# A change to a kernel

A Trainium2 kernel in raw Bass. Each change is traced through the code before it is run; then its result is given, and at the end why.

## The inputs

From the reference program:

~~~python
D_MODEL = 2048
BATCH = 1
SEQ = 256
DEPTH = 2
N_MIXERS = 2
EPS = 1e-6
CHUNK = 128
GMLP_WIDTH = D_MODEL
GMLP_GROUP = 128
GMLP_GROUPS = GMLP_WIDTH // GMLP_GROUP
HEAD_DIM = 128
HEADS_PER_GROUP = D_MODEL // 256
DILATION_CONFIGS = ((128, 1), (512, 4), (2048, 16))
N_DIL = len(DILATION_CONFIGS)
ATTN_WIDTH = HEADS_PER_GROUP * HEAD_DIM
QKV_WIDTH = 3 * N_DIL * ATTN_WIDTH
ROT_DIM = HEAD_DIM // 4
ROPE_THETA = 500000.0
FFN_DIM = 5632
CONV_WIDTH = 3
kernel_name = "hybrid_gmlp_dilated_attn_convffn"
_drawn_inputs = setup_inputs
def setup_inputs(seed: int = 0) -> dict:
    key = jax.random.key(seed)
    ks = jax.random.split(key, 24)
    n_a = (DEPTH + 1) // 2
    n_b = DEPTH // 2
    f32 = jnp.float32
    def dense(k, shape, fan_in):
        return jax.random.normal(k, shape, f32) * (fan_in ** -0.5)
    def gain(k, shape):
        return 1.0 + 0.02 * jax.random.normal(k, shape, f32)
    return {
        "x": jax.random.normal(ks[0], (BATCH, SEQ, D_MODEL), f32),
        "a_ln": gain(ks[1], (n_a, D_MODEL)),
        "a_w_in": dense(ks[2], (n_a, D_MODEL, 2 * GMLP_WIDTH), D_MODEL),
        "a_sgu_ln_g": gain(ks[3], (n_a, GMLP_WIDTH)),
        "a_sgu_ln_b": 0.02 * jax.random.normal(ks[4], (n_a, GMLP_WIDTH), f32),
        "a_w_s": dense(ks[5], (n_a, GMLP_GROUPS, CHUNK, CHUNK), CHUNK),
        "a_b_s": gain(ks[6], (n_a, GMLP_GROUPS, CHUNK)),
        "a_w_out": dense(ks[7], (n_a, GMLP_WIDTH, D_MODEL), GMLP_WIDTH),
        "b_ln": gain(ks[8], (n_b, D_MODEL)),
        "b_w_qkv": dense(ks[9], (n_b, D_MODEL, QKV_WIDTH), D_MODEL),
        "b_w_o": dense(ks[10], (n_b, ATTN_WIDTH, D_MODEL), ATTN_WIDTH),
        "ffn_ln": gain(ks[11], (DEPTH, D_MODEL)),
        "ffn_w_gate": dense(ks[12], (DEPTH, D_MODEL, FFN_DIM), D_MODEL),
        "ffn_w_up": dense(ks[13], (DEPTH, D_MODEL, FFN_DIM), D_MODEL),
        "ffn_conv_w": dense(ks[14], (DEPTH, CONV_WIDTH, FFN_DIM), CONV_WIDTH),
        "ffn_conv_b": 0.02 * jax.random.normal(ks[15], (DEPTH, FFN_DIM), f32),
        "ffn_w_down": dense(ks[16], (DEPTH, FFN_DIM, D_MODEL), FFN_DIM),
        "final_ln": gain(ks[17], (D_MODEL,)),
    }
def setup_inputs(seed=0):
    import zlib
    import numpy as np
    out = dict(_drawn_inputs(seed))
    spreads = {}
    factors = {'a_ln': 3.035,
     'a_sgu_ln_g': 7.091,
     'a_sgu_ln_b': 6.998,
     'a_b_s': 4.583,
     'b_ln': 8.0,
     'ffn_ln': 3.277,
     'ffn_conv_b': 4.669,
     'final_ln': 2.82}
    for name, (base, spread) in spreads.items():
        noise = np.random.default_rng([zlib.crc32(name.encode()), seed]).standard_normal(out[name].shape)
        drawn = base * np.exp(spread * noise) if base else spread * noise
        out[name] = __import__('jax').numpy.asarray(drawn.astype(out[name].dtype))
    for name, factor in factors.items():
        out[name] = (out[name] * factor).astype(out[name].dtype)
    return out
~~~

## The kernel

This version passes the check below. Parts that the changes do not touch are left out, as marked.

~~~python
from contextlib import ExitStack
import numpy as np
import concourse.bass as bass
from concourse import mybir
F32 = mybir.dt.float32
F32R = mybir.dt.float32r
BF16 = mybir.dt.bfloat16
ACT = mybir.ActivationFunctionType
ALU = mybir.AluOpType
AX_X = mybir.AxisListType.X
P = 128
S = 256
D = 2048
KT = D // P
FFN = 5632
FB = FFN // P
HEADS = 8
GROUPS = 3
E = 128
CHUNK = 128
EPS = 1e-6
ROT = E // 4
HALF = ROT // 2
# ... lines 24 to 26 left out
UT = 8
RING = 4
AHEAD = 2
UC = UT * P
U_V = 0
U_U = U_V + KT * KT // UT
U_AO = U_U + KT * KT // UT
# ... lines 34 to 41 stand in the diff
P_U = 0
P_AO = P_U + KT // 2
# ... lines 44 to 50 stand in the diff
X_LOADS = KT // 2
SQUARED_AT = {6: (0, 1), 7: (2,), 8: (3, 4), 9: (5,), 10: (6, 7)}
COLS = 4 * P
BLOCKS = D // COLS
BLOCK_UNITS = KT * 4 // UT
SKEW = 32
LINE = 256
LAST_UNITS = FB * 4 // UT
ENDING = RING
FIRST = 4 * KT // UT
FIRST_KT = UT // 2
# ... lines 62 to 67 left out
ADDED_QKV = 2 * (KT // 2)
ADDED_F1 = 3 * (KT // 2)
GAINS = {1: C_FLN, 2: C_BLN, 3: C_FLN + KT}
NORM_PAIRS = KT // 2
# ... lines 72 to 81 left out
SC = 2 * Q0
def by_parity(ap):
    return ap.rearrange("p (i r) -> p r i", r=2)
def parities(ap):
    return ap.rearrange("p (r i) -> p r i", r=2)
def trunk(nc, w_stream, x_t, gain_d, vecs_d, ln_row, ws_t, bs_row, mask_d, rope_d, fin_row, out):
    with ExitStack() as ctx:
        def sb(name, shape, dt=F32):
            return ctx.enter_context(nc.sbuf_tensor(name, shape, dt))
        def sem(name):
            return ctx.enter_context(nc.semaphore(name))
# ... lines 93 to 102 left out
        X = nc.alloc_sbuf_tensor_at("X", [P, KT, 2 * S], F32R, offset=x_at)
# ... lines 104 to 106 left out
        tok_std = sb("tok_std", [P, 2])
        tok_rinv = sb("tok_rinv", [P, 2])
# ... lines 109 to 115 left out
        rinv = sb("rinv", [P, S])
        std = sb("std", [P, S])
        ssum = sb("ssum", [P, 2 * S])
        sq = sb("sq", [P, 2, S])
        mean_w = sb("mean_w", [P, P])
        eps = sb("eps", [P, 1])
        hc = sb("hc", [P, 2, S])
        tsum = sb("tsum", [P, 2, S])
# ... lines 124 to 127 left out
        ident = sb("ident", [P, P])
# ... lines 129 to 133 left out
        def place(name, at, shape, dt=F32):
            assert at + int(np.prod(shape[1:])) * 4 <= arena_bytes
            return nc.alloc_sbuf_tensor_at(name, shape, dt, offset=arena_at + at)
        hid = [place("hid0", 0, [P, FB, 2 * S], F32R), place("hid1", LINE - SKEW, [P, FB, 2 * S], F32R)]
        BLK = S * 4
        V = place("V", 0, [P, 2, D])
        U = place("U", KT * BLK, [P, KT, S])
        GX = place("GX", 2 * KT * BLK, [P, KT, 2 * S], F32R)
        at = 4 * KT * BLK
# ... lines 143 to 146 left out
        ln_bias = place("ln_bias", 3 * KT * BLK + D * 4, [P, D])
        warm_r = place("warm_r", 2 * KT * BLK, [P, 2 * S], F32R)
        warm_b = place("warm_b", 2 * KT * BLK + 2 * BLK, [P, 2 * S], BF16)
        OX = place("OX", 0, [P, HEADS, 2 * S], F32R)
# ... lines 151 to 162 stand in the diff
        at += 3 * SC * 4
        nmax = place("nmax", at, [P, 2])
        rsum = place("rsum", at + 32, [P, 2])
        rrec = place("rrec", at + 64, [P, 2])
        Z = nc.alloc_sbuf_tensor_at("Z", [P, 2, D], F32, offset=x_at)
        y_junk = nc.alloc_sbuf_tensor_at("y_junk", [P, 2, COLS], F32, offset=x_at + 2 * D * 4)
        fin_gain = nc.alloc_sbuf_tensor_at("fin_gain", [P, D], F32, offset=x_at + 3 * D * 4)
        acc = [ctx.enter_context(nc.psum_tensor(f"acc{i}", [P, 2, 2 * S], F32)) for i in range(2)]
        sc_ps = ctx.enter_context(nc.psum_tensor("sc_ps", [P, 3, 512], F32))
# ... lines 172 to 178 stand in the diff
        raw_half = sem("raw_half")
        hi_half = sem("hi_half")
# ... lines 181 to 192 left out
        units_done = sem("units_done")
# ... lines 194 to 197 left out
        hcopied = sem("hcopied")
        pair_summed = sem("pair_summed")
        half_added = sem("half_added")
        pair_taken = sem("pair_taken")
# ... lines 202 to 206 left out
        ss_added = sem("ss_added")
        ms_ready = sem("ms_ready")
# ... lines 209 to 215 stand in the diff
        v_summed = sem("v_summed")
        v_shift_ready = sem("v_shift_ready")
# ... lines 218 to 235 left out
        swapped = sem("swapped")
        rope_sin = sem("rope_sin")
# ... lines 238 to 245 stand in the diff
        exped = sem("exped")
        rsum_inv = sem("rsum_inv")
        normed = sem("normed")
        p_turned = sem("p_turned")
        pt_ready = sem("pt_ready")
        attended = sem("attended")
        o_hi = sem("o_hi")
        o_ready = sem("o_ready")
# ... lines 254 to 268 left out
        def by_tile(ap):
            return ap.rearrange("p (a b) -> p a b", a=4)
# ... lines 271 to 277 stand in the diff
        def mixed_of(g):
            return V[:, :, P * g:P * (g + 1)]
        def mixed_pair(j):
            return V[:, :, 2 * P * j:2 * P * (j + 1)].rearrange("p n (g t) -> p g n t", g=2)
        def over(ap, n):
            return ap[:, None, :].broadcast_to([P, n, S])
        block = ctx.enter_context(nc.Block())
        @block.sync
        def _(sp):
            def load(u, q, slot):
                sp.dma_start(raw[slot][:, :], w_stream[u, :, :]).then_inc(raw_landed[slot], 16)
# ... lines 289 to 363 left out
        def _(act):
            def split_step(first, s, rounds=0):
                c = first + s + AHEAD
                slot, q = c % RING, rounds + c // RING
                act.wait_ge(raw_landed[slot], 16 * q + 16)
                wait_pos(act, units_done, RING * rounds + (c + 1 - RING))
                nc.scalar.activation(placed(w_hi, slot, c), raw[slot][:, :], ACT.Copy).then_inc(hi_ready, 1)
# ... lines 371 to 387 left out
            def rms(n):
                act.wait_ge(ms_ready, n + 1)
                act.wait_ge(cleared, 4)
                nc.scalar.activation(std[:, :], misc[:, 0:S], ACT.Sqrt, bias=eps[:, :]).then_inc(rms_ready, 1)
# ... lines 392 to 435 left out
            def ffn_evac(layer, pair, j, stage, s, done):
# ... lines 437 to 441 left out
                if stage == 1:
                    act.wait_ge(pair_taken, taken)
                    settled()
                    nc.scalar.activation(conv[:, :], gu[:, 0, 2:S + 2], ACT.Identity,
                                         bias=vecs[:, one(cv + 3 * FB + j)],
                                         scale=vecs[:, one(cv + 2 * FB + j)]).then_inc(tap2, 1)
# ... lines 448 to 454 left out
            def ffn(layer, u0, p0, ud, pd):
                if layer == 0:
                    rms(1)
                else:
                    for s in range(4, 12):
# ... lines 460 to 462 left out
                        for c, stage in DEEP_STAGES.get(s, ()):
                            if stage == 0:
                                wait_pos(act, pair_summed, p0 + c)
# ... lines 466 to 473 left out
                with act.Fori(2 * layer, FB // 2) as i:
                    for s in range(4, 12):
                        c = s // 4 - 1
                        split_step(u0, s, rounds=2 * i)
# ... lines 478 to 488 stand in the diff
                for s in range(4, BLOCKS * LAST_UNITS):
                    if U_D1 + s + AHEAD < UNITS:
                        split_step(U_D1, s)
                    if s % LAST_UNITS < 2 and s >= LAST_UNITS:
                        y_square(s // LAST_UNITS - 1, s % LAST_UNITS)
                nc.scalar.activation(tsum[:, 0, 0:1], eps[:, :], ACT.Sqrt).then_inc(rms_ready, 1)
# ... lines 495 to 499 left out
            nc.scalar.activation(std[:, 0:1], eps[:, :], ACT.Copy).then_inc(rms_ready, 1)
            act.wait_ge(gain_landed, 16)
            def x_high(kt):
                act.wait_ge(x_landed[kt // 2], 16)
                nc.scalar.activation(X[:, kt, 0:S], h[:, kt, :], ACT.Copy, scale=gain[:, kt:kt + 1]).then_inc(x_hi, 1)
            x_high(0)
            act.wait_ge(raw_half, 16)
            nc.scalar.activation(placed(w_hi, 0, 0, 0, UC // 2), raw[0][:, 0:UC // 2], ACT.Copy).then_inc(hi_half, 1)
            x_high(1)
            act.wait_ge(raw_landed[0], 16)
            nc.scalar.activation(placed(w_hi, 0, 0, UC // 2, UC), raw[0][:, UC // 2:UC], ACT.Copy).then_inc(hi_ready, 1)
# ... lines 511 to 514 left out
            for s in range(X_LOADS - AHEAD, BLOCKS * BLOCK_UNITS + 4):
                split_step(U_V, s)
                for i in SQUARED_AT.get(s, ()):
                    wait_pos(act, ss_added, i - 1)
# ... lines 519 to 525 stand in the diff
                    v_evac(0, 0)
                    v_evac(0, 1)
# ... lines 528 to 532 left out
            for k in range(4, KT * KT // UT + 4):
# ... lines 534 to 543 left out
                for jg in range(NORM_PAIRS):
                    if k == gx_step(jg):
                        act.wait_ge(gated, jg + 1)
                        act.wait_ge(v_normed, 2 * BLOCKS)
                        nc.scalar.activation(GX[:, pair_of(jg), 0:S], U[:, pair_of(jg), :], ACT.Copy).then_inc(gx_hi, 1)
# ... lines 549 to 552 left out
            with act.Fori(1, KT // 4) as i:
                for s in range(4, 12):
                    c = s // 4 - 1
                    split_step(U_AO, s, rounds=2 * i)
# ... lines 557 to 570 stand in the diff
                    wait_pos(act, roped, gi)
                    nc.scalar.activation(swap[0:HALF, :, :], QK[par][2 * HALF:3 * HALF, m, :, :], ACT.Copy)\
# ... lines 573 to 583 stand in the diff
                    nc.scalar.activation(sm[:, a:b], sm[:, a:b], ACT.Exp, bias=nmax[:, t:t + 1],
                                         accum_out=rsum[:, t:t + 1]).then_inc(exped, 1)
            def p_turn(h_):
                act.wait_ge(p_turned, h_ + 1)
                for a, b, c in score_parts:
                    nc.scalar.activation(pt[:, a:b], sc_flat[:, c:c + b - a], ACT.Copy).then_inc(pt_ready, 1)
            def head_out(h_):
# ... lines 591 to 627 stand in the diff
                    c = s // 2 - 1
                    split_step(U_WO, s, rounds=i)
                    if s % 2:
                        residual(3, P_WO + 2 * i + c, 2 * i + c)
# ... lines 632 to 636 left out
        def _(dve):
            def split_step(first, s, rounds=0):
                c = first + s + AHEAD
                slot = c % RING
                dve.wait_ge(hi_ready, RING * rounds + c + 1)
                nc.vector.tensor_tensor(placed(w_lo, slot, c), raw[slot][:, :], placed(w_hi, slot, c), ALU.subtract)\
                    .then_inc(lo_ready, 1)
            def sum_pair(pair, s, added):
                dve.wait_ge(hcopied, pair + 1 - added)
                nc.vector.tensor_tensor(tsum[:, :, :], hc[:, :, :], acc[s][:, :, S:2 * S], ALU.add)\
                    .then_inc(pair_summed, 1)
            def inverse_rms(n):
                dve.wait_ge(rms_ready, n + 2)
                to, source = rinv[:, :], std[:, :]
                if n == 2:
                    to, source = parities(to), by_parity(source)
                nc.vector.reciprocal(to, source).then_inc(rinv_ready, 1)
                dve.wait_ge(rinv_ready, n + 1)
            def x_low(n, pr):
                for b in range(2):
                    dve.wait_ge(x_hi, KT * n + 2 * pr + b + 1)
                    to, source, high = X[:, 2 * pr + b, S:2 * S], h[:, 2 * pr + b, :], X[:, 2 * pr + b, 0:S]
# ... lines 659 to 698 left out
            def ffn(layer, u0, p0, ud, pd):
# ... lines 700 to 708 left out
                with dve.Fori(layer, FB // 2) as i:
                    for s in range(4, 12):
                        c = s // 4 - 1
                        split_step(u0, s, rounds=2 * i)
# ... lines 713 to 724 stand in the diff
                if c < BLOCKS - 1 or t:
                    dve.wait_ge(units_done, U_D1 + LAST_UNITS * (c + 1))
                else:
                    dve.wait_ge(first_half_done, 1)
                dve.wait_ge(h_turned, NORM_PAIRS)
                nc.vector.tensor_tensor(turned_h(t, c), by_tile(acc[c % 2][:, t, :]), turned_h(t, c), ALU.add)\
                    .then_inc(y_added, 1)
            def y_gain(c, t):
                dve.wait_ge(fin_landed, 16)
                dve.wait_ge(y_added, 2 * c + t + 1)
                nc.vector.tensor_tensor(by_tile(Z[:, t, COLS * c:COLS * (c + 1)]), turned_h(t, c),
                                        by_tile(fin_gain[:, COLS * c:COLS * (c + 1)]), ALU.mult).then_inc(y_gained, 1)
            def y_out(t):
                dve.wait_ge(fin_rms[t], 1)
                nc.vector.reciprocal(fin_rinv[:, t:t + 1], fin_std[:, t:t + 1]).then_inc(fin_rinv_ready[t], 1)
                dve.wait_ge(fin_rinv_ready[t], 1)
                c = BLOCKS - 1
                nc.vector.scalar_tensor_tensor(by_tile(Z[:, t, COLS * c:COLS * (c + 1)]), turned_h(t, c),
                                               fin_rinv[:, t:t + 1], by_tile(fin_gain[:, COLS * c:COLS * (c + 1)]),
                                               ALU.mult, ALU.mult).then_inc(y_out_dve[t], 1)
# ... lines 745 to 821 left out
            for k in range(4, KT * KT // UT + 4):
# ... lines 823 to 837 left out
                if k == 8:
                    dve.wait_ge(v_std_ready, 1)
                    nc.vector.reciprocal(v_rinv[:, :], v_std[:, :]).then_inc(v_rinv_ready, 1)
# ... lines 841 to 854 left out
            with dve.Fori(1, KT // 4) as i:
                for s in range(4, 12):
                    c = s // 4 - 1
                    split_step(U_AO, s, rounds=2 * i)
                    if s % 4 == 0:
# ... lines 860 to 876 stand in the diff
                    dve.wait_ge(swapped, 2 * gi + 2)
                    nc.vector.tensor_tensor(swap[0:rows, :, :], swap[0:rows, :, :],
                                            rope[0:rows, 1, None, :].broadcast_to([rows, 2, S]), ALU.mult)\
                        .then_inc(rope_sin, 1)
                    nc.vector.tensor_tensor(QK[par][0:rows, m, :, :], QK[par][0:rows, m, :, :],
                                            rope[0:rows, 0, None, :].broadcast_to([rows, 2, S]), ALU.mult)\
                        .then_inc(rope_cos, 1)
                    dve.wait_ge(rope_sin, gi + 1)
                    dve.wait_ge(rope_cos, gi + 1)
                    nc.vector.tensor_tensor(QK[par][0:rows, m, :, :], QK[par][0:rows, m, :, :], swap[0:rows, :, :],
                                            ALU.add).then_inc(roped, 1)
            def mask_scores(h_):
                dve.wait_ge(mask_landed, 16)
                dve.wait_ge(scored, h_ + 1)
                for a, b, c in score_parts:
                    nc.vector.scalar_tensor_tensor(sm[:, a:b], sc_flat[:, c:c + b - a], float(E) ** -0.5, mask[:, a:b],
                                                   ALU.mult, ALU.add).then_inc(masked, 1)
                for t, (a, b, _) in enumerate(score_parts):
                    dve.wait_ge(masked, 2 * h_ + t + 1)
                    nc.vector.reduce_max(nmax[:, t:t + 1], sm[:, a:b], AX_X, negate=True).then_inc(maxed, 1)
            def normalize(h_):
                dve.wait_ge(exped, 2 * h_ + 2)
                nc.vector.reciprocal(rrec[:, :], rsum[:, :]).then_inc(rsum_inv, 1)
                dve.wait_ge(rsum_inv, h_ + 1)
                for t, (a, b, _) in enumerate(score_parts):
                    nc.vector.tensor_scalar(sm[:, a:b], sm[:, a:b], rrec[:, t:t + 1], None, ALU.mult)\
                        .then_inc(normed, 1)
            def head_out(h_):
# ... lines 905 to 934 stand in the diff
                for s in range(2, 6):
                    c = s // 2 - 1
                    if s % 2 == 0:
                        residual(3, P_WO + 2 * i + c, 2 * i + c, c, U_WO + 4 * i + 2 * (c + 1))
# ... lines 939 to 946 left out
        def _(pe):
            def multiply(u, slot, tiles, needs=None):
                pe.wait_ge(lo_ready, u + 1)
                for n, (bank, moving, kt, first, last) in enumerate(tiles):
                    if needs:
                        needs(kt)
                    hi = w_hi[slot][:, n * P:(n + 1) * P]
                    lo = w_lo[slot][:, n * P:(n + 1) * P]
                    nc.tensor.matmul(bank, hi, moving[:, kt, :], start=first, stop=False)
                    op = nc.tensor.matmul(bank[:, S:2 * S], lo, moving[:, kt, 0:S], start=False, stop=last)
                op.then_inc(units_done, 1)
            def tiles_of(pair_set, moving, k_tiles, n):
                at = [n * UT + t for t in range(UT)]
                return [(acc[pair_set][:, a // k_tiles, :], moving, a % k_tiles, a % k_tiles == 0,
                         a % k_tiles == k_tiles - 1) for a in at]
            def token_unit(u, slot, pair_set, moving, k0, k_tiles, needs=None, half=None):
                if half is None:
                    pe.wait_ge(lo_ready, u + 1)
                for j in range(2):
                    if half is not None:
                        pe.wait_ge((lo_half, lo_ready)[j], 1)
                    kt = k0 + j
                    if needs:
                        needs(kt)
                    hi, lo = (placed(w, slot, u, COLS * j, COLS * (j + 1)) for w in (w_hi, w_lo))
                    for t in range(2):
                        bank = acc[pair_set][:, t, :]
                        xh, xl = moving[:, kt, P * t:P * (t + 1)], moving[:, kt, S + P * t:S + P * (t + 1)]
                        nc.tensor.matmul(bank, xh, hi, start=(kt == 0), stop=False)
                        nc.tensor.matmul(bank, xl, hi, start=False, stop=False)
                        op = nc.tensor.matmul(bank, xh, lo, start=False, stop=(kt == k_tiles - 1))
                op.then_inc(units_done, 1)
            def two_pairs(u, pair, moving, k_tiles, needs=None, after=None):
                per = 2 * k_tiles // UT
                for n in range(2 * per):
                    if n % per == 0:
                        wait_pos(pe, pair_summed, pair + n // per - 1)
# ... lines 984 to 987 left out
            def mean_square(n):
                pe.wait_ge(ss_added, NORM_PAIRS * (n + 1))
                for b in range(2):
# ... lines 991 to 996 stand in the diff
                for k in range(FIRST):
                    p, at = k % 2, k // 2 * FIRST_KT
                    if k < 2:
                        wait_pos(pe, pair_summed, pair + p - 1)
# ... lines 1001 to 1022 left out
            def last_down():
# ... lines 1024 to 1036 left out
                for t in range(2):
                    for n in range(LAST_UNITS - ENDING, LAST_UNITS):
# ... lines 1039 to 1041 left out
                        for j in range(2):
                            kt = 2 * n + j
# ... lines 1044 to 1053 left out
            def down(layer, ud, pd):
                with pe.Fori(0, 2) as i:
                    pe.wait_ge(hid_ready, FB * (layer + 1))
                    for c in range(4):
                        wait_pos(pe, pair_summed, pd + 4 * i + c - 1)
                        for n in range(11):
                            def needs(kt, c=c, n=n):
# ... lines 1061 to 1068 left out
            for u in range(BLOCKS * BLOCK_UNITS):
                c = u // BLOCK_UNITS
                if c > 1 and u % BLOCK_UNITS == 0:
                    pe.wait_ge(v_gelued, 2 * (c - 1))
# ... lines 1073 to 1084 stand in the diff
                        pe.wait_ge(v_gelued, 6 + k // 2)
                    wait_pos(pe, pair_summed, P_U + k // 4 - 1)
                multiply(U_U + k, k % RING, tiles_of(k // 4 % 2, X, KT, k % 4))
# ... lines 1088 to 1096 left out
            def gx_needed(kt):
                if kt % 2 == 0:
                    pe.wait_ge(gx_ready, kt // 2 + 1)
# ... lines 1100 to 1122 stand in the diff
                for a, b, c in score_parts:
                    for n in range((b - a) // P):
# ... lines 1125 to 1170 stand in the diff
                for t, (bank, moving, kt, first, last_tile) in zip(kts, out_tiles(n, kts)):
                    hi, lo = w_hi[n][:, t * P:(t + 1) * P], w_lo[n][:, t * P:(t + 1) * P]
                    nc.tensor.matmul(bank, hi, moving[:, kt, :], start=first, stop=False)
                    op = nc.tensor.matmul(bank[:, S:2 * S], lo, moving[:, kt, 0:S], start=False, stop=last_tile)
# ... lines 1175 to 1190 stand in the diff
            multiply(U_WO + 3, 3, out_tiles(3, range(HEADS)))
            with pe.Fori(1, KT // 4) as i:
                two_pairs(U_WO + 4 * i, P_WO + 2 * i, OX, HEADS)
            product(U_F1, P_F1, FB, X, KT, normed_ready(3), 3, deep=True, turn=h_turn)
            last_down()
def blocks(w):
    k, n = w.shape
    return w.reshape(k // P, P, n // P, P).transpose(2, 0, 1, 3)
def head_order():
    first, second, rest = list(range(HALF)), list(range(HALF, ROT)), list(range(ROT, E))
    return first + rest[:HALF] + second + rest[HALF:]
def by_depth(w):
    first = w[:4].reshape(2, 2, KT // FIRST_KT, FIRST_KT, P, P).transpose(2, 0, 3, 1, 4, 5)
    return np.concatenate([first.reshape(4, KT, P, P), w[4:]])
def by_tokens(w):
    return w.reshape(w.shape[0] // 4, 4, w.shape[1], P, P).transpose(0, 2, 1, 3, 4)
def stream(a_w_in, a_w_out, b_w_qkv, b_w_o, gate, up, down):
    w_in = blocks(a_w_in)
# ... lines 1209 to 1217 stand in the diff
    return v.reshape(-1, P).T
def rope_table():
    inv = np.float32(THETA) ** (-np.arange(0, ROT, 2, dtype=np.float32) / np.float32(ROT))
    ang = (np.arange(S, dtype=np.float32)[:, None] * inv[None, :].astype(np.float32)).T
# ... lines 1222 to 1262 left out
~~~

## The check

Each version is built for the chip and then run in the instruction-level simulator with its race detector on. The run must end, and the outputs must be finite and agree with the reference within bounds. A version can fail by a data race, a semaphore race, a deadlock, NaN or inf, wrong values, a read of memory that it has not written, or a refusal by the build. The simulator fills memory that was never written with NaN and refuses most reads of bytes that still belong to an earlier tile. The race detector takes semaphore waits and drains, with what follows from them, as order. Queue order serves between TensorE's matmuls and transposes, except in the row-tile case below; on another engine it does not order a compute instruction's write after an earlier compute instruction's read, whatever the distance. It also counts as data races, when nothing orders them, two engines on one PSUM bank and 32-partition quadrant, reads included; two matmuls from different row tiles of one tiling mode into one bank and quadrant; and two Pool instructions in which different Q7 cores both read or both write the same 16 partitions, the cores being counted from each operand's start partition. A wait on an engine's compute instruction covers its earlier compute instructions. Most reads of SBUF or PSUM bytes last written under another tensor's name are refused, padding included.

## Change 1, to the kernel above

~~~diff
--- before.py
+++ after.py
@@ -34,8 +34,13 @@
 U_F0 = U_AO + KT * KT // UT
 U_D0 = U_F0 + 2 * FB * KT // UT
 U_QKV = U_D0 + KT * FB // UT
-HEAD_UNITS = 3 * GROUPS * KT // UT
-U_WO = U_QKV + HEADS * HEAD_UNITS
+V_TILES = 4
+V_BLOCKS = HEADS * GROUPS // V_TILES
+V_UNITS = V_TILES * KT // UT
+HEAD_UNITS = 2 * GROUPS * KT // UT
+U_HEADS = U_QKV + (V_BLOCKS - 1) * V_UNITS
+U_VLAST = U_HEADS + HEADS * HEAD_UNITS
+U_WO = U_VLAST + V_UNITS
 U_F1 = U_WO + KT * HEADS // UT
 U_D1 = U_F1 + 2 * FB * KT // UT
 UNITS = U_D1 + KT * FB // UT
@@ -44,7 +49,7 @@
 P_F0 = P_AO + KT // 2
 P_D0 = P_F0 + FB
 P_QKV = P_D0 + KT // 2
-HEAD_PAIRS = 5
+HEAD_PAIRS = GROUPS
 P_WO = P_QKV + HEADS * HEAD_PAIRS
 P_F1 = P_WO + KT // 2
 P_D1 = P_F1 + FB
@@ -151,12 +156,11 @@
         at = HEADS * 2 * BLK
         QK = [place(f"QK{i}", at + i * 6 * BLK, [P, GROUPS, 2, S]) for i in range(2)]
         at += 12 * BLK
-        VT = [place(f"VT{i}", at + i * 3 * BLK, [P, GROUPS, 2, P]) for i in range(2)]
-        at += 6 * BLK
-        vrow = place("vrow", at, [P, GROUPS, S])
-        swap = place("swap", at + 3 * BLK, [P, 2, S])
-        rope = place("rope", at + 5 * BLK, [P, 2, S])
-        at += 7 * BLK
+        VA = place("VA", at, [P, 2, HEADS * GROUPS * E])
+        at += 2 * HEADS * GROUPS * E * 4
+        swap = place("swap", at, [P, 2, S])
+        rope = place("rope", at + 2 * BLK, [P, 2, S])
+        at += 4 * BLK
         sm = place("sm", at, [P, SC])
         pt = place("pt", at + SC * 4, [P, SC])
         mask = place("mask", at + 2 * SC * 4, [P, SC])
@@ -172,7 +176,7 @@
         sc_flat = sc_ps[:, :, :].rearrange("p b c -> p (b c)")
         misc = ctx.enter_context(nc.psum_tensor("misc", [P, 512], F32))
         mix_ps = [sc_ps[:, 2, 0:S], misc[:, 0:S]]
-        out_ps = sc_ps[:, 0, 0:S]
+        out_ps = sc_ps[:, 2, 0:S]
         score_parts = ((0, Q0, 0), (Q0, SC, Q0))
         turned = [sc_ps[:, 0, :], sc_ps[:, 1, :], sc_ps[:, 2, :], misc[:, :]]
         raw_landed = [sem(f"raw_landed{i}") for i in range(RING)]
@@ -209,7 +213,6 @@
         rms_ready = sem("rms_ready")
         rinv_ready = sem("rinv_ready")
         gelued = sem("gelued")
-        tok_ms = sem("tok_ms")
         tok_rms = sem("tok_rms")
         tok_rinv_ready = sem("tok_rinv_ready")
         v_gelued = sem("v_gelued")
@@ -238,8 +241,7 @@
         rope_cos = sem("rope_cos")
         roped = sem("roped")
         swap_clear = sem("swap_clear")
-        vh_turned = sem("vh_turned")
-        vh_ready = sem("vh_ready")
+        va_ready = [sem(f"va_ready{t}") for t in range(2)]
         scored = sem("scored")
         masked = sem("masked")
         maxed = sem("maxed")
@@ -271,7 +273,7 @@
         def vec(c):
             return vecs[:, c:c + 1]
         def placed(tiles, slot, u, a=0, b=UC):
-            at = SKEW // 4 if u < U_U else 0
+            at = SKEW // 4 if u < U_U or U_QKV <= u < U_HEADS or U_VLAST <= u < U_WO else 0
             return tiles[slot][:, at + a:at + b]
         def by_chunk(ap):
             return ap.rearrange("p g (n t) -> p g n t", n=2)
@@ -478,11 +480,11 @@
                         ffn_evac(layer, p0 + 2 * i + c, 2 * i + c, s % 4, c, u0 + 8 * i + 4 * (c + 1))
                 def down(i, s):
                     c = s // 11 - 1
-                    split_step(ud, s, rounds=11 * i)
+                    split_step(ud + 44 * i, s)
                     if c >= 0 and s % 11 == 0:
                         residual(2, pd + 4 * i + c, 4 * i + c)
                 if layer == 0:
-                    with act.Fori(0, 2) as i:
+                    for i in range(2):
                         for s in range(4, 48):
                             down(i, s)
             def last_down():
@@ -519,7 +521,6 @@
                     nc.scalar.activation((tsum, hc)[i % 2][:, :, :], h[:, pair_of(i), :], ACT.Square)\
                         .then_inc(x_squared, 1)
                 if s == BLOCK_UNITS + 5:
-                    act.wait_ge(tok_ms, 1)
                     rms(0)
                     nc.scalar.activation(tok_std[:, :], misc[:, S:S + 2], ACT.Sqrt, bias=eps[:, :]).then_inc(tok_rms, 1)
                 if s == BLOCK_UNITS + 6:
@@ -557,14 +558,18 @@
                     if s % 4 == 0:
                         residual(1, P_AO + 2 * i + c, 2 * i + c)
             ffn(0, U_F0, P_F0, U_D0, P_D0)
-            def evac(h_, m, stage, par):
-                pair = P_QKV + HEAD_PAIRS * h_ + m
+            def va_evac(b, done):
+                act.wait_ge(units_done, done)
+                act.wait_ge(tok_rinv_ready, 2)
+                nc.scalar.activation(VA[:, 0, COLS * b:COLS * (b + 1)], acc[b % 2][:, 0, :], ACT.Copy,
+                                     scale=tok_rinv[:, 0:1]).then_inc(va_ready[0], 1)
+            def evac(h_, m, stage):
+                pair, par = P_QKV + HEAD_PAIRS * h_ + m, h_ % 2
                 if stage == 0:
-                    act.wait_ge(units_done, U_QKV + HEAD_UNITS * h_ + (4 * (m + 1) if m < 4 else HEAD_UNITS))
+                    act.wait_ge(units_done, U_HEADS + HEAD_UNITS * h_ + 4 * (m + 1))
                     act.wait_ge(pair_summed, pair)
-                    n = 2 if m < 4 else 1
-                    nc.scalar.activation(hc[:, 0:n, :], acc[(par + m) % 2][:, 0:n, 0:S], ACT.Copy).then_inc(hcopied, 1)
-                if stage == 1 and m < GROUPS:
+                    nc.scalar.activation(hc[:, :, :], acc[(pair - P_QKV + 1) % 2][:, :, 0:S], ACT.Copy).then_inc(hcopied, 1)
+                if stage == 1:
                     gi = GROUPS * h_ + m
                     act.wait_ge(pair_taken, pair + 1 - ADDED_QKV)
                     act.wait_ge(swap_clear, 1)
@@ -573,11 +578,6 @@
                         .then_inc(swapped, 1)
                     nc.scalar.activation(swap[2 * HALF:3 * HALF, :, :], QK[par][0:HALF, m, :, :], ACT.Copy)\
                         .then_inc(swapped, 1)
-            def v_turn(h_, part, par):
-                act.wait_ge(vh_turned, 2 * h_ + part + 1)
-                a, b = ((0, 2), (2, 3))[part]
-                nc.scalar.activation(VT[par][:, a:b, :, :].rearrange("p g a b -> p (g a b)"),
-                                     misc[:, 0:S * (b - a)], ACT.Copy).then_inc(vh_ready, 1)
             def softmax_exp(h_):
                 for t, (a, b, _) in enumerate(score_parts):
                     act.wait_ge(maxed, 2 * h_ + t + 1)
@@ -591,37 +591,40 @@
                 act.wait_ge(attended, h_ + 1)
                 settled()
                 nc.scalar.activation(by_parity(OX[:, h_, 0:S]), parities(out_ps), ACT.Copy).then_inc(o_hi, 1)
-            def head_step(h_, par, t, before, rounds=0, c0=0):
-                split_step(U_QKV + c0, t, rounds=rounds)
-                if before:
-                    if t < 1:
-                        evac(h_ - 1, 4, 0, 1 - par)
-                        v_turn(h_ - 1, 0, 1 - par)
-                    if t == 2:
-                        v_turn(h_ - 1, 1, 1 - par)
-                        p_turn(h_ - 1)
-                    if t == 6:
-                        head_out(h_ - 1)
-                if t >= 4:
-                    evac(h_, t // 4 - 1, t % 4, par)
-                if t == 16:
-                    softmax_exp(h_)
-            rms(2)
-            for t in range(4, HEAD_UNITS):
-                head_step(0, 0, t, False)
-            with act.Fori(0, 3) as i:
-                for k in range(2):
-                    for t in range(HEAD_UNITS):
-                        head_step(2 * i + 1 + k, 1 - k, t, True, rounds=9 * i, c0=HEAD_UNITS * (1 + k))
+            def head_step(h_, t):
+                last = h_ - 1
+                if last >= 0:
+                    if t in (0, 1):
+                        evac(last, GROUPS - 1, t)
+                    if t == 0 and last:
+                        head_out(last - 1)
+                    if t == 4:
+                        softmax_exp(last)
+                    if t == 8:
+                        p_turn(last)
+                if h_ < HEADS and t >= 4 and t % 4 < 2:
+                    evac(h_, t // 4 - 1, t % 4)
+            for s in range(4, (V_BLOCKS - 1) * V_UNITS):
+                split_step(U_QKV, s)
+                if s == 6:
+                    rms(2)
+                    nc.scalar.activation(tok_std[:, :], misc[:, S:S + 2], ACT.Sqrt, bias=eps[:, :]).then_inc(tok_rms, 1)
+                if s >= V_UNITS and s % V_UNITS == 0:
+                    va_evac(s // V_UNITS - 1, U_QKV + s)
+            for h_ in range(HEADS):
+                for t in range(HEAD_UNITS):
+                    split_step(U_HEADS + HEAD_UNITS * h_, t)
+                    if h_ == 0 and t == 0:
+                        va_evac(V_BLOCKS - 2, U_HEADS)
+                    head_step(h_, t)
+            for t in range(V_UNITS):
+                split_step(U_VLAST, t)
+                head_step(HEADS, t)
             last = HEADS - 1
-            for t in range(HEAD_UNITS):
-                head_step(last, 1, t, True, c0=HEAD_UNITS * last)
             split_step(U_WO, 0)
-            evac(last, 4, 0, 1)
-            v_turn(last, 0, 1)
+            p_turn(last)
+            va_evac(V_BLOCKS - 1, U_WO)
             split_step(U_WO, 1)
-            p_turn(last)
-            v_turn(last, 1, 1)
             head_out(last)
             with act.Fori(0, 4) as i:
                 for s in range(2, 6):
@@ -713,12 +716,12 @@
                         ffn_evac(layer, p0 + 2 * i + c, 2 * i + c, s % 4, c)
                 def down(i, s):
                     c = s // 11 - 1
-                    split_step(ud, s, rounds=11 * i)
+                    split_step(ud + 44 * i, s)
                     if c >= 0 and s % 11 == 0:
                         residual(2, pd + 4 * i + c, 4 * i + c, c % 2, ud + 44 * i + 11 * (c + 1))
                         x_low(2, 4 * i + c)
                 if layer == 0:
-                    with dve.Fori(0, 2) as i:
+                    for i in range(2):
                         for s in range(4, 48):
                             down(i, s)
             def y_add(c, t):
@@ -860,17 +863,20 @@
                         residual(1, P_AO + 2 * i + c, 2 * i + c, c, U_AO + 8 * i + 4 * (c + 1))
                         x_low(1, 2 * i + c)
             ffn(0, U_F0, P_F0, U_D0, P_D0)
-            def evac(h_, m, stage, par):
-                pair = P_QKV + HEAD_PAIRS * h_ + m
+            def va_evac(b, done):
+                dve.wait_ge(units_done, done)
+                nc.vector.tensor_scalar(VA[:, 1, COLS * b:COLS * (b + 1)], acc[b % 2][:, 1, :], tok_rinv[:, 1:2], None,
+                                        ALU.mult).then_inc(va_ready[1], 1)
+            def evac(h_, m, stage):
+                pair, par = P_QKV + HEAD_PAIRS * h_ + m, h_ % 2
                 if stage == 0:
-                    n = 2 if m < 4 else 1
                     dve.wait_ge(hcopied, pair + 1 - ADDED_QKV)
-                    nc.vector.tensor_tensor(tsum[:, 0:n, :], hc[:, 0:n, :], acc[(par + m) % 2][:, 0:n, S:2 * S], ALU.add)\
+                    nc.vector.tensor_tensor(tsum[:, :, :], hc[:, :, :], acc[(pair - P_QKV + 1) % 2][:, :, S:2 * S], ALU.add)\
                         .then_inc(pair_summed, 1)
                     dve.wait_ge(pair_summed, pair + 1)
-                    to = QK[par][:, m, :, :] if m < GROUPS else vrow[:, 2 * (m - 3):2 * (m - 3) + n, :]
-                    nc.vector.tensor_tensor(to, tsum[:, 0:n, :], over(rinv, n), ALU.mult).then_inc(pair_taken, 1)
-                if stage == 1 and m < GROUPS:
+                    nc.vector.tensor_tensor(QK[par][:, m, :, :], tsum[:, :, :], over(rinv, 2), ALU.mult)\
+                        .then_inc(pair_taken, 1)
+                if stage == 1:
                     gi = GROUPS * h_ + m
                     rows = 3 * HALF
                     dve.wait_ge(rope_landed, 16)
@@ -905,30 +911,40 @@
                 dve.wait_ge(o_hi, h_ + 1)
                 nc.vector.tensor_tensor(by_parity(OX[:, h_, S:2 * S]), parities(out_ps), by_parity(OX[:, h_, 0:S]),
                                         ALU.subtract).then_inc(o_ready, 1)
-            def head_step(h_, par, t, before, rounds=0, c0=0):
-                split_step(U_QKV + c0, t, rounds=rounds)
-                if before and t == 0:
-                    evac(h_ - 1, 4, 0, 1 - par)
-                if before and t == 6:
-                    head_out(h_ - 1)
-                if t >= 4:
-                    evac(h_, t // 4 - 1, t % 4, par)
-                if t == 15:
-                    mask_scores(h_)
-                if t == 17:
-                    normalize(h_)
-            inverse_rms(2)
-            for t in range(4, HEAD_UNITS):
-                head_step(0, 0, t, False)
-            with dve.Fori(0, 3) as i:
-                for k in range(2):
-                    for t in range(HEAD_UNITS):
-                        head_step(2 * i + 1 + k, 1 - k, t, True, rounds=9 * i, c0=HEAD_UNITS * (1 + k))
+            def head_step(h_, t):
+                last = h_ - 1
+                if last >= 0:
+                    if t in (0, 1):
+                        evac(last, GROUPS - 1, t)
+                    if t == 0 and last:
+                        head_out(last - 1)
+                    if t == 3:
+                        mask_scores(last)
+                    if t == 5:
+                        normalize(last)
+                if h_ < HEADS and t >= 4 and t % 4 < 2:
+                    evac(h_, t // 4 - 1, t % 4)
+            for s in range(4, (V_BLOCKS - 1) * V_UNITS):
+                split_step(U_QKV, s)
+                if s == 6:
+                    inverse_rms(2)
+                    dve.wait_ge(tok_rms, 2)
+                    nc.vector.reciprocal(tok_rinv[:, :], tok_std[:, :]).then_inc(tok_rinv_ready, 1)
+                    dve.wait_ge(tok_rinv_ready, 2)
+                if s >= V_UNITS and s % V_UNITS == 0:
+                    va_evac(s // V_UNITS - 1, U_QKV + s)
+            for h_ in range(HEADS):
+                for t in range(HEAD_UNITS):
+                    split_step(U_HEADS + HEAD_UNITS * h_, t)
+                    if h_ == 0 and t == 0:
+                        va_evac(V_BLOCKS - 2, U_HEADS)
+                    head_step(h_, t)
+            for t in range(V_UNITS):
+                split_step(U_VLAST, t)
+                head_step(HEADS, t)
             last = HEADS - 1
-            for t in range(HEAD_UNITS):
-                head_step(last, 1, t, True, c0=HEAD_UNITS * last)
             split_step(U_WO, 0)
-            evac(last, 4, 0, 1)
+            va_evac(V_BLOCKS - 1, U_WO)
             split_step(U_WO, 1)
             head_out(last)
             with dve.Fori(0, 4) as i:
@@ -991,6 +1007,11 @@
                     op = nc.tensor.matmul(misc[:, 0:S], mean_w[:, :], ssum[:, b * S:(b + 1) * S],
                                           start=(b == 0), stop=(b == 1))
                 op.then_inc(ms_ready, 1)
+            def token_mean_square(n, part):
+                pe.wait_ge(ss_added, NORM_PAIRS * (n + 1))
+                for t in range(2):
+                    for b in range(2):
+                        nc.tensor.matmul(misc[:, S + t:S + t + 1], part(b, t), mean_w[:, 0:1], start=(b == 0), stop=(b == 1))
             def normed_ready(n):
                 return lambda kt: pe.wait_ge(x_ready, KT * n + kt + 1)
             def pairs_by_depth(u, pair, moving, needs, n=None, ms_at=5):
@@ -1073,12 +1094,8 @@
                 token_unit(U_V + u, u % RING, c % 2, X, 2 * (u % BLOCK_UNITS), KT, normed_ready(0) if c == 0 else None,
                            True if u == 0 else None)
                 if u == BLOCK_UNITS + 4:
+                    token_mean_square(0, lambda b, t: ssum[:, S * b + P * t:S * b + P * (t + 1)])
                     mean_square(0)
-                    for t in range(2):
-                        for b in range(2):
-                            op = nc.tensor.matmul(misc[:, S + t:S + t + 1], ssum[:, S * b + P * t:S * b + P * (t + 1)],
-                                                  mean_w[:, 0:1], start=(b == 0), stop=(b == 1))
-                    op.then_inc(tok_ms, 1)
             for k in range(KT * KT // UT):
                 if k % 4 == 0:
                     if k < 8:
@@ -1100,23 +1117,14 @@
             product(U_AO, P_AO, KT // 2, GX, KT, gx_needed, deep=True)
             product(U_F0, P_F0, FB, X, KT, normed_ready(1), 1)
             down(0, U_D0, P_D0)
-            def v_turn(h_, part):
-                pe.wait_ge(pair_taken, P_QKV - ADDED_QKV + HEAD_PAIRS * h_ + 4 + part)
-                if part:
-                    pe.wait_ge(vh_ready, 2 * h_ + 1)
-                a, b = ((0, 2), (2, 3))[part]
-                for n in range(2 * (b - a)):
-                    op = nc.tensor.transpose(misc[:, P * n:P * (n + 1)],
-                                             vrow[:, a + n // 2, P * (n % 2):P * (n % 2 + 1)], ident[:, :])
-                op.then_inc(vh_turned, 1)
-            def scores(h_, par):
+            def scores(h_):
                 pe.wait_ge(roped, GROUPS * (h_ + 1))
                 for g in range(GROUPS):
                     for t in range(2):
-                        q = QK[par][:, g, 0, P * t:P * (t + 1)]
+                        q = QK[h_ % 2][:, g, 0, P * t:P * (t + 1)]
                         a, b = (0, S) if g == 0 else (P * t, P * (t + 1))
                         c = Q0 * t + (S + P * (g - 1) if g else 0)
-                        op = nc.tensor.matmul(sc_flat[:, c:c + b - a], q, QK[par][:, g, 1, a:b], start=True, stop=True)
+                        op = nc.tensor.matmul(sc_flat[:, c:c + b - a], q, QK[h_ % 2][:, g, 1, a:b], start=True, stop=True)
                 op.then_inc(scored, 1)
             def p_turn(h_):
                 pe.wait_ge(normed, 2 * h_ + 2)
@@ -1125,46 +1133,62 @@
                         op = nc.tensor.transpose(sc_flat[:, c + P * n:c + P * (n + 1)], sm[:, a + P * n:a + P * (n + 1)],
                                                  ident[:, :])
                 op.then_inc(p_turned, 1)
-            def attend(h_, par):
+            def attend(h_):
                 pe.wait_ge(pt_ready, 2 * h_ + 2)
-                pe.wait_ge(vh_ready, 2 * (h_ + 1))
+                for t in range(2):
+                    pe.wait_ge(va_ready[t], (GROUPS * h_ + GROUPS - 1) // V_TILES + 1)
+                def v(g, t):
+                    return VA[:, t, E * (GROUPS * h_ + g):E * (GROUPS * h_ + g + 1)]
                 both = pt[:, :].rearrange("p (t c) -> p t c", t=2)
                 for n in range(2):
-                    nc.tensor.matmul(out_ps, VT[par][:, 0, n, :], both[:, :, P * n:P * (n + 1)], start=(n == 0), stop=False)
+                    nc.tensor.matmul(out_ps, v(0, n), both[:, :, P * n:P * (n + 1)], start=(n == 0), stop=False)
                 for t in range(2):
                     for g in range(1, GROUPS):
-                        op = nc.tensor.matmul(out_ps[:, P * t:P * (t + 1)], VT[par][:, g, t, :],
+                        op = nc.tensor.matmul(out_ps[:, P * t:P * (t + 1)], v(g, t),
                                               both[:, t, S + P * (g - 1):S + P * g], start=False,
                                               stop=(t == 1 and g == GROUPS - 1))
                 op.then_inc(attended, 1)
-            def head(h_, par, before, u, needs=None, first=False):
+            def of_last(h_, t):
+                if h_ >= 0:
+                    if t == 2:
+                        scores(h_)
+                    if t == 6:
+                        p_turn(h_)
+                    if t == 9:
+                        attend(h_)
+            def v_block(b, u0, needs=None):
+                for n in range(V_UNITS):
+                    u = u0 + n
+                    token_unit(u, u % RING, b % 2, X, 2 * n, KT, needs)
+                    if b == 0 and n == 5:
+                        token_mean_square(2, lambda b, t: by_parity(ssum[:, S * b:S * (b + 1)])[:, t, :])
+                        mean_square(2)
+                    if b == V_BLOCKS - 1:
+                        of_last(HEADS - 1, n)
+            for b in range(V_BLOCKS - 1):
+                if b < 2:
+                    pe.wait_ge(pair_summed, P_QKV - 1 + b)
+                else:
+                    for t in range(2):
+                        pe.wait_ge(va_ready[t], b - 1)
+                v_block(b, U_QKV + V_UNITS * b, normed_ready(2) if b == 0 else None)
+            for h_ in range(HEADS):
                 for t in range(HEAD_UNITS):
-                    m, b = t // 4, t % 4 // 2
+                    m = t // 4
+                    pair = HEAD_PAIRS * h_ + m
                     if t % 4 == 0:
-                        pe.wait_ge(pair_summed, P_QKV + HEAD_PAIRS * h_ + m - 1)
-                    kts = [(t % 2) * UT + n for n in range(UT)]
-                    slot = (t + (0 if par == 0 else HEAD_UNITS)) % RING
-                    multiply(u + t, slot, [(acc[(par + m) % 2][:, b, :], X, kt, kt == 0, kt == KT - 1) for kt in kts],
-                             needs if t < 2 else None)
-                    if first and t == 3:
-                        mean_square(2)
-                    if before:
-                        if t == 0:
-                            p_turn(h_ - 1)
-                        if t == 1:
-                            v_turn(h_ - 1, 1)
-                        if t == 3:
-                            attend(h_ - 1, 1 - par)
-                    if t == 14:
-                        scores(h_, par)
-                    if t == HEAD_UNITS - 1:
-                        v_turn(h_, 0)
-            head(0, 0, False, U_QKV, normed_ready(2), first=True)
-            with pe.Fori(0, 3) as i:
-                for k in range(2):
-                    head(2 * i + 1 + k, 1 - k, True, U_QKV + HEAD_UNITS * (1 + k) + 2 * HEAD_UNITS * i)
+                        if pair < 2:
+                            for n in range(2):
+                                pe.wait_ge(va_ready[n], V_BLOCKS - 2 + pair)
+                        else:
+                            pe.wait_ge(pair_summed, P_QKV + pair - 1)
+                    u = U_HEADS + HEAD_UNITS * h_ + t
+                    multiply(u, u % RING, [(acc[(pair + 1) % 2][:, t % 4 // 2, :], X, kt, kt == 0, kt == KT - 1)
+                                           for kt in range(t % 2 * UT, t % 2 * UT + UT)])
+                    of_last(h_ - 1, t)
+            pe.wait_ge(pair_summed, P_WO - 1)
+            v_block(V_BLOCKS - 1, U_VLAST)
             last = HEADS - 1
-            head(last, 1, True, U_QKV + HEAD_UNITS * last)
             def out_tiles(n, kts):
                 return [(acc[n // 2][:, n % 2, :], OX, kt, kt == 0, kt == HEADS - 1) for kt in kts]
             def out_part(n, kts):
@@ -1175,16 +1199,15 @@
                 return op
             early = range(HEADS - 1)
             pe.wait_ge(lo_ready, U_WO + 1)
-            pe.wait_ge(pair_summed, P_WO - 1)
+            pe.wait_ge(pair_summed, P_WO)
             out_part(0, early)
-            p_turn(last)
             pe.wait_ge(lo_ready, U_WO + 2)
             out_part(1, early)
-            v_turn(last, 1)
             pe.wait_ge(lo_ready, U_WO + 3)
-            pe.wait_ge(pair_summed, P_WO)
+            for t in range(2):
+                pe.wait_ge(va_ready[t], V_BLOCKS)
             out_part(2, early)
-            attend(last, 1)
+            attend(last)
             pe.wait_ge(o_ready, HEADS)
             for n in range(3):
                 out_part(n, [HEADS - 1]).then_inc(units_done, 1)
@@ -1209,9 +1232,9 @@
     ffn = [np.stack([blocks(g), blocks(u)], 1) for g, u in zip(gate, up)]
     qkv = b_w_qkv.reshape(D, 3, GROUPS, HEADS, E).transpose(3, 2, 1, 0, 4)
     qk = qkv[:, :, 0:2][..., np.array(head_order())].reshape(HEADS, 2 * GROUPS, D, E)
-    qkv = np.concatenate([qk, qkv[:, :, 2]], 1)
+    v = by_tokens(qkv[:, :, 2].reshape(HEADS * GROUPS, KT, P, E))
     parts = [by_tokens(w_in[KT:]), w_in[:KT], by_depth(blocks(a_w_out)), ffn[0], blocks(down[0]),
-             qkv.reshape(-1, P, E), blocks(b_w_o), by_depth(ffn[1].reshape(-1, KT, P, P)), by_tokens(blocks(down[1]))]
+             v[:-1], qk.reshape(-1, P, E), v[-1:], blocks(b_w_o), by_depth(ffn[1].reshape(-1, KT, P, P)), by_tokens(blocks(down[1]))]
     tiles = np.concatenate([p.reshape(-1, P, P) for p in parts])
     return np.ascontiguousarray(tiles.reshape(UNITS, UT, P, P).transpose(0, 2, 1, 3)).reshape(UNITS, P, UC)
 def columns(v):
~~~

### Trace

1. Hunks, in order.
- Constants: V becomes 6 blocks of 8 units, heads have 12 units and 3 pairs.
- Arena: `VA` replaces `VT` and `vrow`; `swap` and `rope` move.
- `out_ps` moves from `sc_ps` bank 0 to bank 2.
- Semaphores: `tok_ms`, `vh_turned`, `vh_ready` go; `va_ready[0..1]` arrive.
- `placed` skews V units.
- ACT and DVE `down` loops are unrolled with `ud + 44 * i`.
- ACT phase A drops the `tok_ms` wait.
- ACT and DVE attention: new `va_evac`, `evac`, `head_step` and loops.
- PE: `token_mean_square`; new `attend`, `of_last`, `v_block`, head loop and tail.
- Host stream: V by tokens, its last block after all q/k.

2. Unit numbers. U_D0 = 272 and U_QKV = 360. U_HEADS = 360 + 5*8 = 400, U_VLAST = 400 + 96 = 496, U_WO = 504. The old total was 8*18 = 144 = 504 - 360, so later units do not move. The stream order `v[:-1]`, `qk`, `v[-1:]` gives 40, 96 and 8 units, which matches.

3. Does each split use the offset that its reader expects? The second `down` trip ends at s = 47: c = 272 + 44 + 47 + 2 = 365, so units 360 to 365 are split there, now with a Python integer c that selects the skew. The V loop starts at s = 4 with c = 366. At the far end `split_step(U_VLAST, 7)` gives c = 505, unskewed, read by `out_part` without an offset. `token_unit` reads through `placed`. The old `rounds=11*i` equals 44 units, so slots and wait values agree.

4. Space and names. OX takes 16 KiB, QK 12, VA 24, swap and rope 4, sm/pt/mask 12: about 68 KiB. `hid0` alone spans 88 KiB of the arena, so it fits. The first VA write waits for `units_done` 368, after all `hid` reads by `down(0)`. Each block writes 512 columns in both token halves, so VA is written under its own name.

5. Mean square. `token_mean_square` runs before `mean_square`, whose last matmul increments `ms_ready`; TensorE matmuls complete in program order by the Trainium skill's TensorE page, so the ACT wait on `ms_ready` covers columns S and S+1. Later `start` matmuls clear bits, not data. For n = 2, `by_parity(...)[:, t, :]` selects tokens 2i+t, agreeing with the parity order that `inverse_rms(2)` gives `rinv`. ACT reaches `rms(2)` after a split needing `units_done` 365; PE produces `ms_ready` after unit 365 itself, which is already split. No cycle there.

6. Accumulator reuse. V blocks 0 to 4 use sets 0,1,0,1,0. Block 2 waits for `va_ready` 1, block 3 for 2, block 4 for 3. Head pair 0 uses set 1 and waits for `va_ready` 4; pair 1 uses set 0 and waits for 5. Middle pair 12 waits for `pair_summed` 68 + 11, so pair 10 has been summed. Pair 23 uses set 0; block 5 uses set 1 and waits for 91, which covers pair 22. ACT reads bank t = 0 and DVE bank t = 1, so `va_evac` creates no shared bank.

7. Can `attend(h)` overwrite `out_ps` before `head_out(h-1)` reads it? The ACT read at t = 0 precedes its `p_turn` at t = 8, whose `pt_ready` the PE awaits. The DVE read at t = 0 precedes `normalize` at t = 5, whose `normed` the PE awaits. Both reads are ordered. Scores and transposes occupy banks 0 and 1, apart from bank 2.

8. Score pipeline in a middle block. PE issues `scores` after unit 2, DVE masks at t = 3, ACT exponentiates at t = 4, DVE normalizes at t = 5, PE turns after unit 6, ACT copies at t = 8, and PE attends after unit 9. Splits run two units ahead, so units 0 to 9 are available, and none of these semaphores needs a later PE step.

9. Does `attend` have its V data each time? It waits for `va_ready[t]` to reach `(GROUPS * h_ + GROUPS - 1) // V_TILES + 1`.
- h = 0: 2//4 + 1 = 1.
- h = 3: 11//4 + 1 = 3.
- h = 5: 17//4 + 1 = 5.
- h = 6: 20//4 + 1 = 6.
- h = 7: 23//4 + 1 = 6.

Head 6 uses V tiles 18, 19 and 20. Block 4 holds tiles 16 to 19 and block 5 holds 20 to 23, so tile 20 really belongs to block 5.

10. When does `va_ready` reach 6? ACT and DVE evacuate blocks 0 to 3 at s = 8, 16, 24, 32 and block 4 at `h_ == 0 and t == 0`: five increments on each semaphore. The sixth is `va_evac(V_BLOCKS - 1, U_WO)`, which waits for `units_done` 504. Units 496 to 503 come only from `v_block(V_BLOCKS - 1, U_VLAST)`, which PE issues after the whole head loop.

11. Where does PE issue `attend(6)`? In the head loop with h_ = 7 and t = 9, `of_last(6, 9)` calls it. At that point units through U_HEADS + 84 + 9 = 493 have been issued, so `units_done` stops at 494. PE waits for `va_ready` 6; that needs `units_done` 504; that needs PE to move on. ACT stalls on slot reuse: t = 11 of head 7 splits c = 497 and may pass with 494, but `split_step(U_VLAST, 0)` has c = 498 and requires 495. ACT cannot even reach its sixth `va_evac`. No other increment of `va_ready` is printed, and the semaphores are new.

12. Tail, briefly. The early output parts read OX heads 0 to 6. DVE's `head_out(6)` at U_VLAST t = 0 comes before the `lo_ready` 505 increment at t = 6, which PE awaits, so that order would hold. `attend(7)` sits after the last V block, so its wait for 6 would be satisfiable. Only head 6 straddles the late block.

13. The circular wait at `attend(6)` is fixed by the program order and occurs on every schedule. The races examined all close, and no illegal operand or space excess appears. The forecast is a hang in the eighth head's units.

Verdict before the run: it deadlocks (chance of passing: 3 in 100).

### Result

The version deadlocked.

~~~text
DeadlockException: Deadlock detected!
simulate(): machine quiescent with 11 timeline(s) still parked — deadlock:
  Core 0: ACT waits for PE, PE waits for ACT.
  The program has branches, so an instruction said to be still to come may never run.
  Core 0: ACT is stuck at I-1948 (Activation, kernel.py:372): units_done (Sem125) is 494 and must be >= 495. PE I-9830 (Matmult, kernel.py:972) would add 1, but comes 22 instructions after I-9807, where PE is stuck; 129 more instructions would add to it.
  Core 0: PE is stuck at I-9807 (EventSemaphore, just before kernel.py:1144): va_ready0 (Sem172) is 5 and must be >= 6. ACT I-1993 (Activation, kernel.py:564) would add 1, but comes 29 instructions after I-1948, where ACT is stuck.
  Core 0: DVE is stuck at I-4251 (TensorTensor, kernel.py:645): hi_ready (Sem123) is 498 and must be >= 499. ACT I-1948 (Activation, kernel.py:372) would add 1, but ACT is stuck at it; 121 more instructions would add to it.
  Core 0: SP is stuck at I-11832 (FusedRegOps, just before kerne
~~~

## Trying a fix

Step 11 of the trace found this: PE is parked in `attend(6)` on `va_ready0`, 5 of 6, and ACT on `units_done`, 494 of 495. `attend(6)` and its evacuations must move behind the last V block, with `scores(7)` kept behind ACT's read of `sc_flat`.

~~~diff
--- before.py
+++ after.py
@@ -597,5 +597,5 @@
                     if t in (0, 1):
                         evac(last, GROUPS - 1, t)
-                    if t == 0 and last:
+                    if t == 0 and 0 < last < HEADS - 1:
                         head_out(last - 1)
                     if t == 4:
@@ -623,6 +623,7 @@
             last = HEADS - 1
             split_step(U_WO, 0)
+            va_evac(V_BLOCKS - 1, U_WO)
+            head_out(last - 1)
             p_turn(last)
-            va_evac(V_BLOCKS - 1, U_WO)
             split_step(U_WO, 1)
             head_out(last)
@@ -917,5 +918,5 @@
                     if t in (0, 1):
                         evac(last, GROUPS - 1, t)
-                    if t == 0 and last:
+                    if t == 0 and 0 < last < HEADS - 1:
                         head_out(last - 1)
                     if t == 3:
@@ -946,4 +947,5 @@
             split_step(U_WO, 0)
             va_evac(V_BLOCKS - 1, U_WO)
+            head_out(last - 1)
             split_step(U_WO, 1)
             head_out(last)
@@ -1120,4 +1122,5 @@
             def scores(h_):
                 pe.wait_ge(roped, GROUPS * (h_ + 1))
+                wait_pos(pe, pt_ready, 2 * h_)
                 for g in range(GROUPS):
                     for t in range(2):
@@ -1155,5 +1158,5 @@
                     if t == 6:
                         p_turn(h_)
-                    if t == 9:
+                    if t == 9 and h_ < HEADS - 2:
                         attend(h_)
             def v_block(b, u0, needs=None):
@@ -1198,5 +1201,5 @@
                     op = nc.tensor.matmul(bank[:, S:2 * S], lo, moving[:, kt, 0:S], start=False, stop=last_tile)
                 return op
-            early = range(HEADS - 1)
+            early = range(HEADS - 2)
             pe.wait_ge(lo_ready, U_WO + 1)
             pe.wait_ge(pair_summed, P_WO)
@@ -1207,9 +1210,11 @@
             for t in range(2):
                 pe.wait_ge(va_ready[t], V_BLOCKS)
+            attend(last - 1)
             out_part(2, early)
+            pe.wait_ge(o_ready, HEADS - 1)
             attend(last)
             pe.wait_ge(o_ready, HEADS)
             for n in range(3):
-                out_part(n, [HEADS - 1]).then_inc(units_done, 1)
+                out_part(n, range(HEADS - 2, HEADS)).then_inc(units_done, 1)
             multiply(U_WO + 3, 3, out_tiles(3, range(HEADS)))
             with pe.Fori(1, KT // 4) as i:
~~~

Unit 503 and both sixth `va_evac` calls now come before `attend(6)`. ACT writes `pt` for head 7 only after `attended` reaches 7, and PE waits for `o_ready` 7 before it rewrites `out_ps`. The early parts read heads 0 to 5; heads 6 and 7 are added after `o_ready` 8. The new `pt_ready` wait restores the order that the moved `attend(6)` gave. A fault in never-executed tail code or in left-out `settled` remains the main risk. Chance of passing: 79 in 100.

The patched version passed the check.

The run confirms the new order through the tail; it was not run on a chip. The patch cures the fault, giving up the overlap of `attend(6)` with head 7's units. "The new `pt_ready` wait restores the order" is false: ACT's `p_turn(6)` at t = 8 precedes its split of unit 496 at t = 10, and PE already awaits that unit's `lo_ready` before `scores(7)`. That wait is redundant.

## Why change 1 failed

A wait can be met only if its increments do not depend on work queued behind it in the waiting engine. The code's own index, `(3*6 + 2)//4 + 1` = 6, puts V tile 20 in block 5, whose matmuls PE issued later. Before the change each head carried its own V units, turned into `VT` before its `attend`. The waits are in the program, so a chip would hang too (not run). The hang page of the Trainium skill lists unsatisfiable semaphore waits as a cause.

The trace in hindsight. The forecast was right: steps 9 to 11 decided it, and they hold. Step 4's 12 KiB for sm, pt and mask rests on `Q0`, whose line is left out. The stop lay past the mean square of step 5 and the waits of step 6 up to the eighth head. Block 5's wait for 91 in step 6 was first reached in the patched version, which passed. Step 12's place for `head_out(6)` stays untested, because the patched version moves that call into the tail.

To carry over. When per-head work is regrouped into blocks that straddle heads and the last block is issued late, compute for each consumer the block index it waits for, and check that nothing which that block's increment depends on is queued behind the wait in the waiting engine. Where that engine is PE, the block's matmuls must come before the wait.
